# A change to a kernel

A Trainium2 kernel in Tile. Each change is traced through the code before it is run; then its result is given, and at the end why.

## The inputs

From the reference program:

~~~python
D_MODEL = 1024
BATCH = 1
SEQ = 1024
DEPTH = 1
DEC_BATCH = 8
DEC_SEQ = 8
PAST_LEN = 1024
PAGE_SIZE = 128
D_CONV = D_MODEL // 4
D_ATTN = D_MODEL - D_CONV
HEAD_DIM = 64
N_HEADS = D_ATTN // HEAD_DIM
D_IN = 2 * D_CONV + 3 * D_ATTN
CONV_A_WIDTH = 31
DILATED_GROUPS = ((128, 1), (512, 4), (2048, 16))
MAX_WINDOW = 2048
BAND_BLOCK = 128
D_FF = ((8 * D_MODEL // 3 + 255) // 256) * 256
FFN_CONV_WIDTH = 3
EPS = 1e-6
NEG_INF = -1e30
SCALE = HEAD_DIM ** -0.5
kernel_name = 'hymba_conformer_dilated_convffn_step'
_drawn_inputs = setup_inputs
def setup_inputs(seed: int = 0) -> dict:
    key = jax.random.key(seed)
    ks = jax.random.split(key, 24)
    f32 = jnp.float32
    def nrm(k, shape, scale):
        return jax.random.normal(k, shape, f32) * scale
    win = min(MAX_WINDOW, PAST_LEN)
    return {
        'x_prompt': nrm(ks[0], (BATCH, SEQ, D_MODEL), 1.0),
        'x_sample': nrm(ks[1], (DEC_BATCH, DEC_SEQ, D_MODEL), 1.0),
        'cache_k_win': nrm(ks[2], (DEPTH, DEC_BATCH, win, N_HEADS, HEAD_DIM), 1.0),
        'cache_v_win': nrm(ks[3], (DEPTH, DEC_BATCH, win, N_HEADS, HEAD_DIM), 1.0),
        'state_conv_a': nrm(ks[4], (DEPTH, DEC_BATCH, CONV_A_WIDTH - 1, D_CONV), 0.5),
        'state_conv_ffn': nrm(ks[5], (DEPTH, DEC_BATCH, FFN_CONV_WIDTH - 1, D_FF), 1.0),
        'norm_mix_g': 1.0 + nrm(ks[6], (DEPTH, D_MODEL), 0.1),
        'w_in': nrm(ks[7], (DEPTH, D_MODEL, D_IN), D_MODEL ** -0.5),
        'conv_a_w': nrm(ks[8], (DEPTH, CONV_A_WIDTH, D_CONV), CONV_A_WIDTH ** -0.5),
        'conv_a_b': nrm(ks[9], (DEPTH, D_CONV), 0.02),
        'ln_a_g': 1.0 + nrm(ks[10], (DEPTH, D_CONV), 0.1),
        'ln_a_b': nrm(ks[11], (DEPTH, D_CONV), 0.02),
        'w_out': nrm(ks[12], (DEPTH, D_CONV + D_ATTN, D_MODEL), (D_CONV + D_ATTN) ** -0.5),
        'norm_ffn_g': 1.0 + nrm(ks[13], (DEPTH, D_MODEL), 0.1),
        'w_ffn_gate': nrm(ks[14], (DEPTH, D_MODEL, D_FF), D_MODEL ** -0.5),
        'w_ffn_up': nrm(ks[15], (DEPTH, D_MODEL, D_FF), D_MODEL ** -0.5),
        'ffn_conv_w': nrm(ks[16], (DEPTH, FFN_CONV_WIDTH, D_FF), FFN_CONV_WIDTH ** -0.5),
        'ffn_conv_b': nrm(ks[17], (DEPTH, D_FF), 0.02),
        'w_ffn_down': nrm(ks[18], (DEPTH, D_FF, D_MODEL), D_FF ** -0.5),
        'norm_final_g': 1.0 + nrm(ks[19], (D_MODEL,), 0.1),
    }
def setup_inputs(seed=0):
    import zlib
    import numpy as np
    out = dict(_drawn_inputs(seed))
    spreads = {}
    factors = {'conv_a_b': 4.304, 'ln_a_b': 8.0, 'ffn_conv_b': 5.623}
    for name, (base, spread) in spreads.items():
        noise = np.random.default_rng([zlib.crc32(name.encode()), seed]).standard_normal(out[name].shape)
        drawn = base * np.exp(spread * noise) if base else spread * noise
        out[name] = __import__('jax').numpy.asarray(drawn.astype(out[name].dtype))
    for name, factor in factors.items():
        out[name] = (out[name] * factor).astype(out[name].dtype)
    return out
~~~

## The kernel

This version passes the check below. Parts that the changes do not touch are left out, as marked.

~~~python
from contextlib import ExitStack, contextmanager
import numpy as np
import concourse.bass as bass
import concourse.bacc as bacc
import concourse.tile as tile
from concourse import mybir
from concourse.bass_utils import run_bass_kernel_spmd
from concourse.masks import make_identity
F32 = mybir.dt.float32
F32R = mybir.dt.float32r
AF = mybir.ActivationFunctionType
ALU = mybir.AluOpType
PSUM = bass.MemoryType.PSUM
P = 128
D = 1024
S = 1024
B = 8
T = 8
NS = B * T
N = S + NS
KT = D // P
DC = 256
NP = 6
DFF = 2816
NF = DFF // P
CW = 31
NCACHE = 768
NKEY = NCACHE + NS
EPS = 1e-6
BIG = 1e30
LN2 = float(np.log(2.0))
CHUNKS = ((0, 384), (384, 384), (768, 320))
QSPLIT = (3, 3, 3, 3, 3, 3, 2, 2)
TAIL = ((0, 384), (384, 384), (768, 320))
CH = 384
NCH = NCACHE // CH
TB, WB, ZA, ZF, GA = 6, 6, 4, 11, 2
KB, QB, YB, HB, UB, PT = 5, 1, 7, 5, 2, 3
SBUFS = {"S": (3, 3, 2), "U": (3, 3, 1)}
NS1, PN = 4, 4
HEADS = (0, 6)
PARTS = (3, 3, 2)
PUMP, GB = 5, 1
GW = 2 + S + B * (T + 2)
SAMPLE_POS = [p for p in range(512) if p % 16 < 8] + list(range(512, 1024))
C_GMIX, C_GFFN, C_GFIN = 0, 8, 16
C_AW, C_AB, C_LG, C_LB = 24, 24 + 62, 24 + 64, 24 + 66
C_FW, C_FB = 92, 92 + 66
NPAR = C_FB + 22
def trunk_kernel(tc, xT, w_in, w_out, w_gate, w_up, w_down, par, kc, vc, sa, sf, pmask, smask,
                 yT, kT, vT, ca, cas, cf):
    nc = tc.nc
    with (
        tc.tile_pool(name="const", bufs=1) as cp,
        tc.tile_pool(name="big", bufs=TB) as tp,
        tc.tile_pool(name="w", bufs=WB) as wp,
        tc.tile_pool(name="small", bufs=4) as sp,
        tc.tile_pool(name="spill", bufs=1, space=bass.MemoryType.DRAM) as dp,
    ):
        cnt = [0]
        def nm(s):
            cnt[0] += 1
            return f"{s}_{cnt[0]}"
        zone = {}
        @contextmanager
        def zones(name, right=False):
            kw = dict(side=("right" if right else "left"), reuse_waits="tile")
            with (tc.tile_pool(name="sb" + name, bufs=1, **kw) as zone[name],
                  tc.tile_pool(name="ps" + name, bufs=1, space=PSUM, **kw) as zone[name + "ps"]):
                yield
        main = [None, 0]
        @contextmanager
        def main_zone(name, nz):
            with zones(name):
                main[:] = [name, nz]
                yield
        def bank(z, tag, bufs):
            return zone[z + "ps"].tile([P, 512], F32, tag=tag, name=nm(tag), bufs=bufs)
        def zt(z, tag, bufs, s, w=N, dt=F32):
            return zone[z].tile([P, w], dt, tag=tag, name=nm(s), bufs=bufs)
        def keep(s, w=N):
            return tp.tile([P, w], F32, tag="T", name=nm(s))
        def zbig(s, dt=F32, w=N):
            return zt(main[0], "Z", main[1], s, w, dt)
        ident = cp.tile([P, P], F32, name="ident")
        make_identity(nc, ident)
        prm = cp.tile([P, NPAR], F32, name="prm")
        nc.sync.dma_start(prm, par)
        ones = cp.tile([P, P], F32, name="ones")
        nc.vector.memset(ones, 1.0)
        onesc = cp.tile([P, P], F32, name="onesc")
        nc.vector.memset(onesc, 1.0 / DC)
        def col(c):
            return prm[:, c:c + 1]
        def load_w(src, nk, lo_eng):
            w = nk * P
            raw = wp.tile([P, w], F32, tag="W", name=nm("wr"))
            nc.sync.dma_start(raw if len(src.shape) == 2 else raw.rearrange("p (m c) -> p m c", m=src.shape[1]), src)
            hi = wp.tile([P, w], F32R, tag="W", name=nm("wh"))
            nc.scalar.activation(hi, raw, AF.Copy)
            lo = wp.tile([P, w], F32R, tag="W", name=nm("wl"))
            lo_eng.tensor_sub(lo, raw, hi.bitcast(F32))
            return hi.rearrange("p (k c) -> p k c", c=P), lo.rearrange("p (k c) -> p k c", c=P)
        def load_cache(Z, src):
            t = zt(Z, "C", SBUFS[Z][0], "cr", 4 * CH)
            nc.sync.dma_start(t, src)
            return t.rearrange("p (j s) -> p j s", j=4)
        def gemm(w, x, nk, evac, chunks=CHUNKS):
            whi, wlo = w
            for (t0, n) in chunks:
                ps = bank(*gbank[0])
                for k in range(nk):
                    xh, xl = x[k]
                    nc.tensor.matmul(ps[:, :n], whi[:, k, :], xh[:, t0:t0 + n], start=(k == 0), stop=False)
                    nc.tensor.matmul(ps[:, :n], whi[:, k, :], xl[:, t0:t0 + n], start=False, stop=False)
                    nc.tensor.matmul(ps[:, :n], wlo[:, k, :], xh[:, t0:t0 + n], start=False, stop=(k == nk - 1))
                evac(ps, t0, n)
        gbank = [("S", "g", 4)]
        rbank = [("S", "ss", 2)]
        def rstd(sq, div, new, width=N):
            ps = bank(*rbank[0])
            nt = -(-width // P)
            size = [min(P, width - i * P) for i in range(nt)]
            for i, n in enumerate(size):
                nc.tensor.matmul(ps[:n, i:i + 1], sq[:, i * P:i * P + n], ones[:, 0:1], start=True, stop=True)
            v = sp.tile([P, 9], F32, tag="rv", name=nm("rv"), bufs=2)[:, :nt]
            nc.vector.memset(v, 1.0)
            nf = width // P
            nc.vector.tensor_scalar(v[:, 0:nf], ps[:, 0:nf], 1.0 / div, EPS, op0=ALU.mult, op1=ALU.add)
            if nf < nt:
                n = size[-1]
                nc.vector.tensor_scalar(v[:n, nf:nt], ps[:n, nf:nt], 1.0 / div, EPS, op0=ALU.mult, op1=ALU.add)
            r = sp.tile([P, 9], F32, tag="rr", name=nm("rr"), bufs=2)[:, :nt]
            nc.vector.reciprocal(r, v)
            nc.scalar.activation(r, r, AF.Sqrt)
            t = sp.tile([P, 9], F32, tag="rt", name=nm("rt"), bufs=2)[:, :nt]
            nc.vector.tensor_mul(t, r, r)
            nc.vector.scalar_tensor_tensor(t, t, -0.5, v, op0=ALU.mult, op1=ALU.mult)
            nc.vector.scalar_tensor_tensor(r, t, 1.5, r, op0=ALU.add, op1=ALU.mult)
            rb = new("rb")
            for c0 in range(0, width, 512):
                pb = bank(*rbank[0])
                w = min(512, width - c0)
                for i in range(c0 // P, -(-(c0 + w) // P)):
                    n = size[i]
                    nc.tensor.transpose(pb[:, i * P - c0:i * P - c0 + n], r[:n, i:i + 1].to_broadcast([n, P]),
                                        ident[:n, :n])
                nc.scalar.activation(rb[:, c0:c0 + w], pb[:, :w], AF.Copy)
            return rb
        def sum_squares(xs, eng, new, pool=()):
            acc = new("sqa")
            nc.scalar.activation(acc, xs[0], AF.Square)
            for i, x in enumerate(xs[1:]):
                s = new("sq")
                if i + 1 in pool:
                    nc.gpsimd.tensor_mul(s, x, x)
                else:
                    nc.scalar.activation(s, x, AF.Square)
                eng.tensor_add(acc, s, acc)
            return acc
        def scaled_split(x, c):
            hi = zt(main[0], "X", 16, "xh", N, F32R)
            nc.scalar.activation(hi, x, AF.Copy, scale=c)
            lo = zt(main[0], "X", 16, "xl", N, F32R)
            nc.vector.scalar_tensor_tensor(lo, x, c, hi.bitcast(F32), op0=ALU.mult, op1=ALU.subtract)
            return hi, lo
        mixed = [dp.tile([P, N], F32, name=f"mixed{i}") for i in range(KT)]
        def load_mixed(i, raw, new):
            nc.sync.dma_start(raw, mixed[i])
            hi, lo = new("mh"), new("ml")
            nc.scalar.activation(hi, raw, AF.Copy)
            nc.vector.tensor_sub(lo, raw, hi.bitcast(F32))
            return hi, lo
        zs = zones("S", True)
        zs.__enter__()
        za = main_zone("A", ZA)
        za.__enter__()
        x0, w0 = [], []
        for k in range(KT):
            t = keep("x")
            nc.sync.dma_start(t, xT[k * P:(k + 1) * P, :])
            x0.append(t)
            if k < 2:
                w0.append(load_w(w_in[2 - 2 * k], KT, nc.gpsimd if k else nc.vector))
        h = [scaled_split(x0[k], col(C_GMIX + k)) for k in range(KT)]
        R = rstd(sum_squares(x0, nc.vector, zbig, (1, 3, 5)), D, zbig)
        def first_gemms(sg, gp, se):
            ps = [[bank("A", "g", GA), bank("A", "g", GA), bank("S", "g", 4)], [bank("S", "g", 4) for _ in CHUNKS]]
            for k in range(KT):
                xh, xl = h[k]
                for (whi, wlo), banks in zip(w0, ps):
                    for (t0, n), o in zip(CHUNKS, banks):
                        nc.tensor.matmul(o[:, :n], whi[:, k, :], xh[:, t0:t0 + n], start=(k == 0), stop=False)
                        nc.tensor.matmul(o[:, :n], whi[:, k, :], xl[:, t0:t0 + n], start=False, stop=False)
                        nc.tensor.matmul(o[:, :n], wlo[:, k, :], xh[:, t0:t0 + n], start=False, stop=(k == KT - 1))
            for (t0, n), o in zip(CHUNKS, ps[0]):
                nc.scalar.activation(sg[:, t0:t0 + n], o[:, :n], AF.Copy)
            for (t0, n), o in zip(CHUNKS, ps[1]):
                m = min(n, S - t0)
                nc.scalar.activation(gp[:, 30 + t0:30 + t0 + m], o[:, :m], AF.Copy)
                if m < n:
                    nc.scalar.activation(se[:, :, 30:30 + T], o[:, m:n].rearrange("p (b t) -> p b t", t=T), AF.Copy)
            nc.vector.tensor_mul(sg, sg, R)
            nc.scalar.activation(sg, sg, AF.Sigmoid)
            nc.vector.tensor_mul(sg, sg, R)
            nc.vector.tensor_mul(gp[:, 30:30 + S], gp[:, 30:30 + S], sg[:, :S])
            nc.vector.tensor_mul(se[:, :, 30:30 + T], se[:, :, 30:30 + T],
                                 sg[:, S:N].rearrange("p (b t) -> p b t", t=T))
        def a_branch(i):
            gp = keep("gp")
            se = sp.tile([P, B, 30 + T], F32, tag="se", name=nm("se"), bufs=2)
            nc.gpsimd.memset(gp[:, 0:30], 0.0)
            nc.sync.dma_start(se[:, :, 0:30], sa[i])
            sg = zbig("sg")
            def ev_gate(ps, t0, n):
                nc.vector.tensor_mul(sg[:, t0:t0 + n], ps[:, :n], R[:, t0:t0 + n])
                nc.scalar.activation(sg[:, t0:t0 + n], sg[:, t0:t0 + n], AF.Sigmoid)
                nc.vector.tensor_mul(sg[:, t0:t0 + n], sg[:, t0:t0 + n], R[:, t0:t0 + n])
            def ev_val(ps, t0, n):
                m = min(n, S - t0)
                nc.vector.tensor_mul(gp[:, 30 + t0:30 + t0 + m], ps[:, :m], sg[:, t0:t0 + m])
                if m < n:
                    nc.vector.tensor_mul(se[:, :, 30:30 + T], ps[:, m:n].rearrange("p (b t) -> p b t", t=T),
                                         sg[:, S:N].rearrange("p (b t) -> p b t", t=T))
            if i == 0:
                first_gemms(sg, gp, se)
            else:
                gate = load_w(w_in[2 + i], KT, nc.gpsimd)
                val = load_w(w_in[i], KT, nc.gpsimd)
                gemm(gate, h, KT, ev_gate)
                gemm(val, h, KT, ev_val)
            nc.sync.dma_start(ca[i], gp[:, S:S + 30])
            nc.sync.dma_start(cas[i], se[:, :, T:T + 30])
            acc = keep("cacc")
            def conv():
                yield from conv_steps(i, gp, se, acc)
            return acc, conv()
        def conv_steps(i, gp, se, acc):
            accs = acc[:, S:N].rearrange("p (b t) -> p b t", t=T)
            eng = nc.vector
            w0 = C_AW + CW * i
            eng.tensor_scalar(acc[:, :S], gp[:, 0:S], col(w0), col(C_AB + i), op0=ALU.mult, op1=ALU.add)
            eng.tensor_scalar(accs, se[:, :, 0:T], col(w0), col(C_AB + i), op0=ALU.mult, op1=ALU.add)
            for j in range(1, CW):
                eng.scalar_tensor_tensor(acc[:, :S], gp[:, j:j + S], col(w0 + j), acc[:, :S],
                                         op0=ALU.mult, op1=ALU.add)
                eng.scalar_tensor_tensor(accs, se[:, :, j:j + T], col(w0 + j), accs,
                                         op0=ALU.mult, op1=ALU.add)
                yield
        def a_norm(cv):
            for (t0, n) in CHUNKS:
                ps = bank(*rbank[0])
                for i in range(2):
                    nc.tensor.matmul(ps[:, :n], onesc, cv[i][:, t0:t0 + n], start=(i == 0), stop=(i == 1))
                for i in range(2):
                    nc.vector.scalar_tensor_tensor(cv[i][:, t0:t0 + n], ps[:, :n], -1.0, cv[i][:, t0:t0 + n],
                                                   op0=ALU.mult, op1=ALU.add)
            ra = rstd(sum_squares(cv, nc.vector, zbig), DC, zbig)
            for i in range(2):
                o = cv[i]
                nc.vector.scalar_tensor_tensor(o, o, col(C_LG + i), ra, op0=ALU.mult, op1=ALU.mult)
                nc.scalar.activation(o, o, AF.Silu, bias=col(C_LB + i))
                nc.sync.dma_start(mixed[i], o)
        spill = {}
        def by_class(x):
            return x[:, :S].rearrange("p (c j) -> p j c", c=4)
        def project(p, pump):
            W = [load_w(w_in[4 + 6 * c + p], KT, nc.gpsimd) for c in range(3)]
            dq = dp.tile([2, P, 2, S], F32, name=nm("dq"))
            dk = dp.tile([2, 2, 64, S], F32, name=nm("dk"))
            dv = dp.tile([2, S, P], F32, name=nm("dv"))
            if p < NS1:
                new, vn = zt("S", "new", 2, "new", 2 * NS), zt("S", "vn", 2, "vn", P)
            else:
                new, vn = cp.tile([P, 2 * NS], F32, name=nm("new")), cp.tile([P, P], F32, name=nm("vn"))
            vn = vn[:NS, :]
            spill[p] = (dq, dk, dv), new, vn
            xs = {}
            def product(c, chunks):
                if c not in xs:
                    xs[c] = keep("qkv")
                x = xs[c]
                def ev(ps, t0, n):
                    m = min(n, S - t0)
                    nc.vector.tensor_mul(by_class(x)[:, t0 // 4:(t0 + m) // 4, :],
                                         ps[:, :m].rearrange("p (j c) -> p j c", c=4),
                                         R[:, t0:t0 + m].rearrange("p (j c) -> p j c", c=4))
                    if m < n:
                        nc.vector.tensor_mul(x[:, S:N], ps[:, m:n], R[:, S:N])
                gemm(W[c], h, KT, ev, chunks)
            def split_qk(c, hi, lo, cols):
                x = xs[c][:, cols]
                if c == 0:
                    nc.scalar.activation(hi, x, AF.Copy, scale=-0.125)
                    nc.vector.scalar_tensor_tensor(lo, x, -0.125, hi.bitcast(F32), op0=ALU.mult, op1=ALU.subtract)
                else:
                    nc.scalar.activation(hi, x, AF.Copy)
                    nc.vector.tensor_sub(lo, x, hi.bitcast(F32))
            def sample_part(c):
                if c < 2:
                    nc.scalar.activation(new[:, c * NS:(c + 1) * NS], xs[c][:, S:N], AF.Copy,
                                         scale=(1.0 if c else -0.125))
                else:
                    pt = bank(*gbank[0])
                    nc.tensor.transpose(pt[:NS, :P], xs[c][:, S:N], ident)
                    nc.scalar.activation(vn, pt[:NS, :P], AF.Copy)
            def prompt_part(c):
                x = xs[c]
                if c < 2:
                    hi, lo = zbig("qkh", F32R, S), zbig("qkl", F32R, S)
                    split_qk(c, hi, lo, slice(0, S))
                if c == 0:
                    for part, t, eng in ((0, hi, nc.scalar.copy), (1, lo, nc.vector.tensor_copy)):
                        tw = zbig("qw", F32R, S)
                        eng(tw.rearrange("p (n c j) -> p n c j", c=4, j=32),
                            t.bitcast(F32).rearrange("p (c n j) -> p n c j", c=4, j=32))
                        for hd in range(2):
                            for way, u in ((0, t), (1, tw)):
                                nc.sync.dma_start(dq[hd, part * 64:part * 64 + 64, way, :],
                                                  u[hd * 64:hd * 64 + 64, :].bitcast(F32))
                elif c == 1:
                    nc.sync.dma_start(kT[p * P:(p + 1) * P, :], x)
                    for part, t in ((0, hi), (1, lo)):
                        nc.sync.dma_start(dk[:, part], t.bitcast(F32))
                else:
                    nc.sync.dma_start(vT[p * P:(p + 1) * P, :], x)
                    vs = [zbig("vs", F32R, S).rearrange("p (t c d) -> p t c d", c=2, d=64) for _ in range(2)]
                    for i0 in (0, 4):
                        pt = bank(*gbank[0])
                        for i in range(4):
                            nc.tensor.transpose(pt[:, i * P:(i + 1) * P], x[:, (i0 + i) * P:(i0 + i + 1) * P], ident)
                        for hd in range(2):
                            src = pt.rearrange("p (t c) -> p t c", c=P)[:, :, hd * 64:hd * 64 + 64]
                            nc.scalar.activation(vs[hd][:, i0:i0 + 4, 0, :], src, AF.Copy)
                            nc.vector.tensor_sub(vs[hd][:, i0:i0 + 4, 1, :], src,
                                                 vs[hd][:, i0:i0 + 4, 0, :].bitcast(F32))
                    for hd in range(2):
                        nc.sync.dma_start(dv[hd].rearrange("(t p) d -> p t d", p=P),
                                          vs[hd].rearrange("p t c d -> p t (c d)").bitcast(F32))
            for c in range(3):
                product(c, CHUNKS)
                pump()
                sample_part(c)
                prompt_part(c)
        def sample_masks(Z):
            mask = zt(Z, "smk", 1, "smk", NKEY)
            nc.sync.dma_start(mask, smask)
            z = zt(Z, "qz", 1, "qz", 3 * P)
            nc.gpsimd.memset(z, 0.0)
            return mask, z
        def sample_attention(p, Z, masks):
            mask, z = masks
            SB, PB = SBUFS[Z][1:]
            _, new, vn = spill[p]
            za, zg = z[:, :P], [z[:, (1 + g) * P:(2 + g) * P] for g in range(2)]
            for hd in range(2):
                r = slice(hd * 64, hd * 64 + 64)
                src = new[r, :NS]
                nc.vector.tensor_copy(za[r, :].rearrange("p (b c) -> p b c", c=2 * T)[:, :, hd * T:hd * T + T],
                                      src.rearrange("p (b t) -> p b t", t=T))
                for g in range(2):
                    o = 16 * g + hd * T
                    nc.vector.tensor_copy(zg[g][r, :].rearrange("p (j c) -> p j c", c=32)[:, :, o:o + T],
                                          src.rearrange("p (j g t) -> p g j t", g=2, t=T)[:, g])
            st = sp.tile([P, 4], F32, tag="sst", name=nm("sst"), bufs=2)
            y = zt(Z, "S", SB, "sy", NKEY)
            for c in range(NCH):
                ps = bank(Z, "ss", PB)
                n = CH
                first = None
                if c == NCH - 1:
                    n += NS
                    first = nc.tensor.matmul(ps[:, CH:n], za, new[:, NS:], start=True, stop=True)
                for g in range(2):
                    t = load_cache(Z, kc[p, g, c])
                    for j in range(4):
                        with ExitStack() as order:
                            if first:
                                order.enter_context(tc.issue_after(first.ins))
                            nc.tensor.matmul(ps[32 * j:32 * j + 32, :CH], zg[g][:, 32 * j:32 * j + 32], t[:, j],
                                             start=(g == 0), stop=(g == 1))
                nc.vector.tensor_tensor_reduce(out=y[:, c * CH:c * CH + n], in0=ps[:, :n],
                                               in1=mask[:, c * CH:c * CH + n], op0=ALU.add, op1=ALU.min, scale=1.0,
                                               scalar=(st[:, 0:1] if c else 3e38), accum_out=st[:, c:c + 1])
            nc.scalar.activation(y, y, AF.Exp, bias=st[:, 1:2], scale=-1.0, accum_out=st[:, 2:3])
            nc.vector.reciprocal(st[:, 3:4], st[:, 2:3])
            pT = zt(Z, "S", SB, "spt", 7 * P)
            for k0, nk in ((0, 4), (4, 3)):
                pt = bank(Z, "ss", PB)
                for k in range(nk):
                    n = min(P, NKEY - (k0 + k) * P)
                    nc.tensor.transpose(pt[:n, k * P:(k + 1) * P], y[:, (k0 + k) * P:(k0 + k) * P + n], ident)
                for (a, e, n) in ([(0, 4, P)] if k0 == 0 else [(0, 2, P), (2, 3, NS)]):
                    nc.scalar.activation(pT[:n, (k0 + a) * P:(k0 + e) * P], pt[:n, a * P:e * P], AF.Copy)
            o2 = zt(Z, "S", SB, "so", 2 * P)
            for g in range(2):
                po = bank(Z, "ss", PB)
                for j in range(4):
                    nc.tensor.matmul(po[32 * j:32 * j + 32, :P], pT[:NS, 6 * P + 32 * j:6 * P + 32 * j + 32], vn,
                                     start=True, stop=False)
                for c in range(NCH):
                    t = load_cache(Z, vc[p, g, c])
                    for k in range(CH // P):
                        i = CH // P * c + k
                        for j in range(4):
                            nc.tensor.matmul(po[32 * j:32 * j + 32, :P], pT[:, i * P + 32 * j:i * P + 32 * j + 32],
                                             t[:, j, k * P:(k + 1) * P], start=False, stop=(i == 5))
                nc.scalar.activation(o2[:, g * P:(g + 1) * P], po[:, :P], AF.Copy, scale=st[:, 3:4])
            pt = bank(Z, "ss", PB)
            for g in range(2):
                nc.tensor.transpose(pt[:, g * P:(g + 1) * P], o2[:, g * P:(g + 1) * P], ident)
            osm = sp.tile([P, NS], F32, tag="osm", name=nm("osm"), bufs=2)
            for hd in range(2):
                r = slice(hd * 64, hd * 64 + 64)
                for g in range(2):
                    src = pt[r, g * P:(g + 1) * P].rearrange("p (j c) -> p j c", j=4)
                    o = 16 * g + hd * T
                    nc.vector.tensor_copy(osm[r, :].rearrange("p (j g t) -> p g j t", g=2, t=T)[:, g],
                                          src[:, :, o:o + T])
            nc.sync.dma_start(mixed[2 + p][:, S:N], osm)
        loaded = {}
        def load_head(p, hd):
            dq, dk, dv = spill[p][0]
            q = zt("P", "Q", QB, "qs", 2 * S, F32R)
            nc.sync.dma_start(q.bitcast(F32), dq[hd].rearrange("d w s -> d (w s)"))
            ks = []
            for part in range(2):
                t = zt("P", "K", KB, "kk", S, F32R)
                for half in range(2):
                    nc.sync.dma_start(t[64 * half:64 * half + 64].bitcast(F32), dk[hd, part])
                ks.append(t)
            vf = zt("P", "K", KB, "vf", S, F32R).rearrange("p (t d) -> p t d", d=P)
            nc.sync.dma_start(vf.bitcast(F32), dv[hd].rearrange("(t p) d -> p t d", p=P))
            vw = zt("P", "K", KB, "vw", S, F32R).rearrange("p (t d) -> p t d", d=P)
            for c in range(4):
                nc.sync.dma_start(vw[32 * c:32 * c + 32].bitcast(F32),
                                  dv[hd, c * 256:c * 256 + 256].rearrange("(t p) d -> p t d", p=32))
            loaded[p, hd] = q, ks, vf, vw
        def tiny(s, w):
            n = 32 if w <= 32 else P
            return zt("P", f"tiny{n}", (8 if n == 32 else 2), s, n)[:, :w]
        def exchange(a, b, n):
            e = tiny("xe", 32 * n).rearrange("p (i g n k) -> p i g n k", i=4, g=2, k=4)
            own = pmk[:, 2 * 256 + P:]
            for g, v in enumerate((a, b)):
                nc.vector.tensor_mul(e[:, :, g], v[:, None].to_broadcast([P, 4, n, 4]),
                                     own[:, :, None, None].to_broadcast([P, 4, n, 4]))
            ps = bank("P", "s", 2)
            nc.tensor.matmul(ps[:, :32 * n], pmk[:, 2 * 256:2 * 256 + P], e.rearrange("p i g n k -> p (i g n k)"),
                             start=True, stop=True)
            f = tiny("xf", 32 * n).rearrange("p (m k) -> p m k", k=4)
            nc.vector.tensor_mul(f, ps[:, :32 * n].rearrange("p (m k) -> p m k", k=4),
                                 own[:, None].to_broadcast([P, 8 * n, 4]))
            r = tiny("xr", 8 * n)
            nc.vector.tensor_reduce(r, f, axis=mybir.AxisListType.X, op=ALU.add)
            return r.rearrange("p (i g n) -> p g n i", i=4, g=2)
        def scores(p, hd, u):
# ... lines 458 to 461 left out
            def some(jobs):
                ps = bank("P", "s", 2)
                y = zt("P", "Y", YB, "y", 512)
                o = 0
                for (qq, k, mask, n, c) in jobs:
                    for a in range(2):
                        nc.tensor.matmul(ps[:, o:o + n], qq, k[a], start=(a == 0), stop=(a == 1))
                    o += n
                o = 0
                for (qq, k, mask, n, c) in jobs:
                    nc.vector.tensor_tensor_reduce(out=y[:, o:o + n], in0=ps[:, o:o + n], in1=mask, op0=ALU.add,
                                                   op1=ALU.min, scale=1.0, scalar=3e38, accum_out=st[:, c:c + 1])
                    (near if c < 4 else far).append(y[:, o:o + n])
                    o += n
            jobs = []
            for c in range(4):
                n = P * (u + 1)
                jobs.append((q[:, c * 256 + u * P:c * 256 + u * P + P], [k[:, c * 256:c * 256 + n] for k in ks],
                             pmk[:, 512 - n:512], n, 4 + c))
            if u == 0:
                some(jobs)
            else:
                some(jobs[:2])
                some(jobs[2:])
# ... lines 486 to 498 left out
        def weighted(p, hd, u, sc, den, un):
# ... lines 500 to 524 left out
            for jobs in group:
# ... lines 526 to 536 left out
                for ts, v, dst in jobs:
# ... lines 538 to 551 left out
                    o += n
            ot = zt("P", "H", HB, "ot", 512)
            nc.scalar.activation(ot[r0, :], po[r1, :], AF.Copy)
            nc.vector.tensor_add(un[u][r0, :], po[r0, :], ot[r0, :])
        def normalise(p, den, un):
# ... lines 557 to 560 left out
            for u in range(2):
                db = zt("P", "H", HB, "db", 512).rearrange("p (k h d) -> p k h d", k=4, h=2)
                nc.vector.tensor_copy(db, dn[:, u::2].rearrange("p h k -> p k h")[:, :, :, None].to_broadcast([P, 4, 2, 64]))
                rt = bank("P", "t", PT)
                for c in range(4):
                    nc.tensor.transpose(rt[:, c * P:c * P + P], db[:, c].rearrange("p h d -> p (h d)"), ident)
                c = zt("P", "H", HB, "cat", 512)
                nc.vector.tensor_mul(c.rearrange("p (j c) -> p c j", c=4),
                                     rt.rearrange("p (c j) -> p c j", c=4), un[u].rearrange("p (c j) -> p c j", c=4))
                nc.sync.dma_start(mixed[2 + p][:, u * 512:u * 512 + 512], c)
        before = []
        def prompt_heads(i0, i1):
            for i in range(i0, i1):
                p, hd = divmod(i, 2)
                if hd == 0:
                    un = [zt("P", "un", UB, "un", 512) for _ in range(2)]
                    den = sp.tile([P, 32], F32, tag="den", name=nm("den"), bufs=2)
                    den = den.rearrange("p (g n k) -> p g n k", g=2, k=4)
                    state[p] = den, un
                for u in range(2):
                    if (p, hd) not in loaded:
                        load_head(p, hd)
                    sc = scores(p, hd, u)
                    if u == 0 and i + 1 < min(2 * NP, 2 * len(spill)):
                        load_head(*divmod(i + 1, 2))
                    finish()
                    before.append((p, hd, u, sc, *state[p]))
        state = {}
        def finish():
            for b in before:
                weighted(*b)
                if b[1:3] == (1, 1):
                    normalise(b[0], *b[4:])
            before.clear()
        cv, steps = zip(*[a_branch(i) for i in range(2)])
        steps = list(steps)
        def pump(n=PUMP):
            for _ in range(n):
                while steps:
                    try:
                        next(steps[0])
                        break
                    except StopIteration:
                        steps.pop(0)
        masks = sample_masks("S")
        for p in range(NS1):
            project(p, pump)
            sample_attention(p, "S", masks)
            if p == PN:
                pump(100)
                a_norm(cv)
        zs.__exit__(None, None, None)
        gbank[0] = rbank[0] = ("A", "g", GA)
        zp = zones("P", True)
        zp.__enter__()
        pmk = zt("P", "pmk", 1, "pmk", 2 * 256 + P + 4)
        nc.sync.dma_start(pmk, pmask)
        i = 0
        for p in range(NS1, NP):
            prompt_heads(i, HEADS[p - NS1])
            i = HEADS[p - NS1]
            project(p, pump)
            if p == PN:
                pump(100)
                a_norm(cv)
        za.__exit__(None, None, None)
        zr, zg, zu = zones("R"), zones("G"), zones("U")
        zr.__enter__()
        zg.__enter__()
        zu.__enter__()
        gbank[0] = ("G", "g", GB)
        x2 = []
        first = [0]
        def load_part(n, raw, new):
            k0 = first[0]
            first[0] += n
            return k0, [load_mixed(i, raw("mx"), new) for i in range(k0, k0 + n)]
        def out_part(k0, part):
            n = len(part)
            for m in range(KT):
                w = load_w(w_out[m, :, k0 * P:(k0 + n) * P], n, nc.gpsimd)
                if k0 == 0:
                    x2.append(keep("x2") if m >= KT - TB else zt("R", "x2", KT - TB, "x2"))
                    nc.sync.dma_start(x2[m], xT[m * P:(m + 1) * P, :])
                def ev(ps, t0, n, x=x2[m]):
                    nc.vector.tensor_add(x[:, t0:t0 + n], ps[:, :n], x[:, t0:t0 + n])
                gemm(w, part, n, ev)
        def staged(s):
            return zt("G", "XR", 1, s)
        def g_part(s):
            return zt("G", "X", 2 * max(PARTS[:-1]), s, N, F32R)
        part = load_part(PARTS[0], staged, g_part)
        masks = sample_masks("U")
        for p in range(NS1, NP):
            sample_attention(p, "U", masks)
        prompt_heads(i, 2 * NP)
        finish()
        out_part(*part)
        for n in PARTS[1:-1]:
            out_part(*load_part(n, staged, g_part))
        zu.__exit__(None, None, None)
        zg.__exit__(None, None, None)
        zp.__exit__(None, None, None)
        rbank[0] = ("F", "r", 2)
        gbank[0] = ("F", "g", 5)
        zf = main_zone("F", ZF)
        zf.__enter__()
        out_part(*load_part(PARTS[-1], zbig, lambda s: zt("F", "X", 16, s, N, F32R)))
        h2 = [scaled_split(x2[k], col(C_GFFN + k)) for k in range(KT)]
        R2 = rstd(sum_squares(x2, nc.vector, zbig), D, zbig)
        sft = zt("F", "sft", 1, "sft", NF * B * 2).rearrange("p (j b t) -> p j b t", b=B, t=2)
        nc.sync.dma_start(sft, sf)
        cfo = zt("F", "cfo", 1, "cfo", NF * 18).rearrange("p (j c) -> p j c", c=18)
        def ffn_tile(j):
            wg = load_w(w_gate[j], KT, nc.gpsimd)
            wu = load_w(w_up[j], KT, nc.gpsimd)
            gb = zbig("gb", F32, GW)
            gs = gb[:, 2 + S:GW].rearrange("p (b t) -> p b t", t=T + 2)
            nc.gpsimd.memset(gb[:, 0:2], 0.0)
            nc.gpsimd.tensor_copy(gs[:, :, 0:2], sft[:, j])
            def ev_gate(ps, t0, n):
                m = min(n, S - t0)
                nc.vector.tensor_mul(gb[:, 2 + t0:2 + t0 + m], ps[:, :m], R2[:, t0:t0 + m])
                if m < n:
                    nc.vector.tensor_mul(gs[:, :, 2:2 + T], ps[:, m:n].rearrange("p (b t) -> p b t", t=T),
                                         R2[:, S:N].rearrange("p (b t) -> p b t", t=T))
            gemm(wg, h2, KT, ev_gate)
            nc.gpsimd.tensor_copy(cfo[:, j, 0:2], gb[:, S:S + 2])
            nc.gpsimd.tensor_copy(cfo[:, j, 2:18].rearrange("p (b t) -> p b t", t=2), gs[:, :, T:T + 2])
            cvt = zbig("fc", F32, GW)
            W = GW - 2
            nc.vector.tensor_scalar(cvt[:, :W], gb[:, 0:W], col(C_FW + 3 * j), col(C_FB + j),
# ... lines 693 to 696 left out
            nc.scalar.activation(cvt[:, :W], cvt[:, :W], AF.Silu)
            u = zbig("u")
            def ev_up(ps, t0, n):
                nc.vector.tensor_mul(u[:, t0:t0 + n], ps[:, :n], R2[:, t0:t0 + n])
            gemm(wu, h2, KT, ev_up)
            nc.vector.tensor_mul(u[:, :S], u[:, :S], cvt[:, :S])
            cs = cvt[:, 2 + S:GW].rearrange("p (b t) -> p b t", t=T + 2)[:, :, 0:T]
# ... lines 704 to 710 left out
        def down(j0, act):
            nj = len(act)
            for m in range(KT):
                w = load_w(w_down[m, :, j0 * P:(j0 + nj) * P], nj, nc.gpsimd)
                def ev(ps, t0, n, x=x2[m]):
                    nc.vector.tensor_add(x[:, t0:t0 + n], ps[:, :n], x[:, t0:t0 + n])
                gemm(w, act, nj, ev)
        j0, before = 0, None
# ... lines 719 to 755 left out
        def last_norm(acc, t0, n):
            R3 = rstd(acc, D, zbig, n)[:, :n]
            for m in range(KT):
                x = x2[m][:, t0:t0 + n]
                if m % 2 == 0:
                    nc.vector.scalar_tensor_tensor(x, x, col(C_GFIN + m), R3, op0=ALU.mult, op1=ALU.mult)
                else:
                    nc.gpsimd.tensor_mul(x, x, R3)
                    nc.scalar.activation(x, x, AF.Copy, scale=col(C_GFIN + m))
                nc.sync.dma_start(yT[m * P:(m + 1) * P, t0:t0 + n], x)
# ... lines 766 to 773 left out
def _neg_log_count(delta):
    c = ((delta >= 0) & (delta <= 128)).astype(np.int64)
    c += (delta >= 0) & (delta <= 512) & (delta % 4 == 0)
    c += (delta >= 0) & (delta <= 2048) & (delta % 16 == 0)
    return np.where(c > 0, -np.log(np.maximum(c, 1).astype(np.float64)), BIG).astype(np.float32)
def _prompt_mask():
    p = np.arange(P)
    c, j = p // 32, p % 32
    near = 4 * (j[:, None] - j) + c[:, None] - c
    near = np.concatenate([near + P, near], axis=1)
    near = np.where((near >= 0) & (near <= 128), 0.0, BIG)
    e = p[:, None] + P - np.arange(2 * P)
    n = ((e >= 0) & (e <= 128)).astype(np.int64) + ((e >= 0) & (e % 4 == 0))
    far = np.where(n > 0, -np.log(np.maximum(n, 1).astype(np.float64)), BIG)
    same = j[:, None] == j
    own = c[:, None] == np.arange(4)
    return np.concatenate([near, far, same, own], axis=1).astype(np.float32)
def _sample_mask():
    t = np.arange(T)
    out = np.full((B, 2, T, NKEY), BIG, np.float32)
    out[..., :NCACHE] = _neg_log_count(1024 + t[:, None] - np.asarray(SAMPLE_POS))
    for b in range(B):
        out[b, :, :, NCACHE + b * T:NCACHE + b * T + T] = _neg_log_count(t[:, None] - t)
    return out.reshape(P, NKEY)
def kernel(**inputs):
    f = {k: np.asarray(v) for k, v in inputs.items()}
    con = np.ascontiguousarray
    def wtiles(w):
        k, m = w.shape
        return con(w.reshape(k // P, P, m // P, P).transpose(2, 1, 0, 3).reshape(m // P, P, k))
    def cols(v):
        return v.reshape(-1, P).T
# ... lines 806 to 814 left out
    ins = {
        'xT': np.concatenate([f['x_prompt'][0], f['x_sample'].reshape(NS, D)], axis=0).T,
        'w_in': wtiles(w_in), 'w_out': wtiles(f['w_out'][0]),
        'w_gate': wtiles(f['w_ffn_gate'][0]), 'w_up': wtiles(f['w_ffn_up'][0]),
        'w_down': wtiles(f['w_ffn_down'][0]),
        'par': par,
# ... lines 821 to 830 left out
    for k, a in ins.items():
        a = con(a)
        arrays["in_" + k] = a
        args.append(nc.dram_tensor("in_" + k, a.shape, mybir.dt.from_np(a.dtype), kind="ExternalInput").ap())
    for k, s in outs.items():
        args.append(nc.dram_tensor("out_" + k, s, F32, kind="ExternalOutput").ap())
# ... lines 837 to 841 left out
    order = np.arange(S) % 4 * (S // 4) + np.arange(S) // 4
# ... lines 843 to 851 left out
~~~

## The check

Each version is built for the chip and then run in the instruction-level simulator with its race detector on. The run must end, and the outputs must be finite and agree with the reference within bounds. A version can fail by a data race, a semaphore race, a deadlock, NaN or inf, wrong values, a read of memory that it has not written, or a refusal by the build. The simulator fills memory that was never written with NaN and refuses most reads of bytes that still belong to an earlier tile. Tile gives a tile its slot at its first write; tiles of one tag take their slots in the order in which the code first writes them, while other ready work may be reordered; a deadlock over slots is found when the kernel is built.

## Change 1, to the kernel above

~~~diff
--- before.py
+++ after.py
@@ -35,12 +35,13 @@
 CH = 384
 NCH = NCACHE // CH
 TB, WB, ZA, ZF, GA = 6, 6, 4, 11, 2
-KB, QB, YB, HB, UB, PT = 5, 1, 7, 5, 2, 3
+KB, QB, YB, HB, UB, PT = 5, 1, 7, 5, 2, 2
 SBUFS = {"S": (3, 3, 2), "U": (3, 3, 1)}
-NS1, PN = 4, 4
-HEADS = (0, 6)
+NS1, PN = 3, 3
+HEADS = (2,6,9)
 PARTS = (3, 3, 2)
-PUMP, GB = 5, 1
+PUMP, GB = 5, 2
+X2, X2D = 8, 2
 GW = 2 + S + B * (T + 2)
 SAMPLE_POS = [p for p in range(512) if p % 16 < 8] + list(range(512, 1024))
 C_GMIX, C_GFFN, C_GFIN = 0, 8, 16
@@ -101,21 +102,28 @@
             lo = wp.tile([P, w], F32R, tag="W", name=nm("wl"))
             lo_eng.tensor_sub(lo, raw, hi.bitcast(F32))
             return hi.rearrange("p (k c) -> p k c", c=P), lo.rearrange("p (k c) -> p k c", c=P)
+        cached = []
         def load_cache(Z, src):
             t = zt(Z, "C", SBUFS[Z][0], "cr", 4 * CH)
-            nc.sync.dma_start(t, src)
+            cached.append(nc.sync.dma_start(t, src).ins)
             return t.rearrange("p (j s) -> p j s", j=4)
-        def gemm(w, x, nk, evac, chunks=CHUNKS):
+        def gemm(w, x, nk, evac, banks=None):
             whi, wlo = w
-            for (t0, n) in chunks:
-                ps = bank(*gbank[0])
-                for k in range(nk):
-                    xh, xl = x[k]
-                    nc.tensor.matmul(ps[:, :n], whi[:, k, :], xh[:, t0:t0 + n], start=(k == 0), stop=False)
-                    nc.tensor.matmul(ps[:, :n], whi[:, k, :], xl[:, t0:t0 + n], start=False, stop=False)
-                    nc.tensor.matmul(ps[:, :n], wlo[:, k, :], xh[:, t0:t0 + n], start=False, stop=(k == nk - 1))
-                evac(ps, t0, n)
-        gbank = [("S", "g", 4)]
+            order = [(c, k) for c in range(len(CHUNKS)) for k in range(nk)]
+            if banks:
+                order = [(c, k) for k in range(nk) for c in range(len(CHUNKS))]
+            ps = {}
+            for c, k in order:
+                t0, n = CHUNKS[c]
+                if k == 0:
+                    ps[c] = bank(*(banks[c] if banks else gbank[0]))[:, :n]
+                xh, xl = x[k]
+                nc.tensor.matmul(ps[c], whi[:, k, :], xh[:, t0:t0 + n], start=(k == 0), stop=False)
+                nc.tensor.matmul(ps[c], whi[:, k, :], xl[:, t0:t0 + n], start=False, stop=False)
+                nc.tensor.matmul(ps[c], wlo[:, k, :], xh[:, t0:t0 + n], start=False, stop=(k == nk - 1))
+                if k == nk - 1:
+                    evac(ps[c], t0, n)
+        gbank = [("S", "g", 3)]
         rbank = [("S", "ss", 2)]
         def rstd(sq, div, new, width=N):
             ps = bank(*rbank[0])
@@ -185,7 +193,7 @@
         h = [scaled_split(x0[k], col(C_GMIX + k)) for k in range(KT)]
         R = rstd(sum_squares(x0, nc.vector, zbig, (1, 3, 5)), D, zbig)
         def first_gemms(sg, gp, se):
-            ps = [[bank("A", "g", GA), bank("A", "g", GA), bank("S", "g", 4)], [bank("S", "g", 4) for _ in CHUNKS]]
+            ps = [[bank("A", "g", GA), bank("A", "g", GA), bank("A", "r", 1)], [bank("S", "g", 3) for _ in CHUNKS]]
             for k in range(KT):
                 xh, xl = h[k]
                 for (whi, wlo), banks in zip(w0, ps):
@@ -266,7 +274,7 @@
             return x[:, :S].rearrange("p (c j) -> p j c", c=4)
         def project(p, pump):
             W = [load_w(w_in[4 + 6 * c + p], KT, nc.gpsimd) for c in range(3)]
-            dq = dp.tile([2, P, 2, S], F32, name=nm("dq"))
+            dq = dp.tile([2, 2, 64, S], F32, name=nm("dq"))
             dk = dp.tile([2, 2, 64, S], F32, name=nm("dk"))
             dv = dp.tile([2, S, P], F32, name=nm("dv"))
             if p < NS1:
@@ -276,7 +284,7 @@
             vn = vn[:NS, :]
             spill[p] = (dq, dk, dv), new, vn
             xs = {}
-            def product(c, chunks):
+            def product(c):
                 if c not in xs:
                     xs[c] = keep("qkv")
                 x = xs[c]
@@ -287,7 +295,8 @@
                                          R[:, t0:t0 + m].rearrange("p (j c) -> p j c", c=4))
                     if m < n:
                         nc.vector.tensor_mul(x[:, S:N], ps[:, m:n], R[:, S:N])
-                gemm(W[c], h, KT, ev, chunks)
+                last = p == NP - 1 and c == 2
+                gemm(W[c], h, KT, ev, ([("A", "g", GA)] * GA + [("A", "r", 1)]) if last else None)
             def split_qk(c, hi, lo, cols):
                 x = xs[c][:, cols]
                 if c == 0:
@@ -309,19 +318,11 @@
                 if c < 2:
                     hi, lo = zbig("qkh", F32R, S), zbig("qkl", F32R, S)
                     split_qk(c, hi, lo, slice(0, S))
-                if c == 0:
-                    for part, t, eng in ((0, hi, nc.scalar.copy), (1, lo, nc.vector.tensor_copy)):
-                        tw = zbig("qw", F32R, S)
-                        eng(tw.rearrange("p (n c j) -> p n c j", c=4, j=32),
-                            t.bitcast(F32).rearrange("p (c n j) -> p n c j", c=4, j=32))
-                        for hd in range(2):
-                            for way, u in ((0, t), (1, tw)):
-                                nc.sync.dma_start(dq[hd, part * 64:part * 64 + 64, way, :],
-                                                  u[hd * 64:hd * 64 + 64, :].bitcast(F32))
-                elif c == 1:
-                    nc.sync.dma_start(kT[p * P:(p + 1) * P, :], x)
+                if c < 2:
+                    if c:
+                        nc.sync.dma_start(kT[p * P:(p + 1) * P, :], x)
                     for part, t in ((0, hi), (1, lo)):
-                        nc.sync.dma_start(dk[:, part], t.bitcast(F32))
+                        nc.sync.dma_start((dq, dk)[c][:, part], t.bitcast(F32))
                 else:
                     nc.sync.dma_start(vT[p * P:(p + 1) * P, :], x)
                     vs = [zbig("vs", F32R, S).rearrange("p (t c d) -> p t c d", c=2, d=64) for _ in range(2)]
@@ -338,7 +339,7 @@
                         nc.sync.dma_start(dv[hd].rearrange("(t p) d -> p t d", p=P),
                                           vs[hd].rearrange("p t c d -> p t (c d)").bitcast(F32))
             for c in range(3):
-                product(c, CHUNKS)
+                product(c)
                 pump()
                 sample_part(c)
                 prompt_part(c)
@@ -422,7 +423,9 @@
         def load_head(p, hd):
             dq, dk, dv = spill[p][0]
             q = zt("P", "Q", QB, "qs", 2 * S, F32R)
-            nc.sync.dma_start(q.bitcast(F32), dq[hd].rearrange("d w s -> d (w s)"))
+            nc.sync.dma_start(q[:, :S].bitcast(F32), dq[hd].rearrange("a d s -> (a d) s"))
+            nc.gpsimd.tensor_copy(q[:, S:].rearrange("p (n c j) -> p n c j", c=4, j=32),
+                                  q[:, :S].bitcast(F32).rearrange("p (c n j) -> p n c j", c=4, j=32))
             ks = []
             for part in range(2):
                 t = zt("P", "K", KB, "kk", S, F32R)
@@ -610,7 +613,7 @@
                 pump(100)
                 a_norm(cv)
         zs.__exit__(None, None, None)
-        gbank[0] = rbank[0] = ("A", "g", GA)
+        gbank[0], rbank[0] = ("A", "g", GA), ("A", "r", 1)
         zp = zones("P", True)
         zp.__enter__()
         pmk = zt("P", "pmk", 1, "pmk", 2 * 256 + P + 4)
@@ -641,7 +644,8 @@
                 w = load_w(w_out[m, :, k0 * P:(k0 + n) * P], n, nc.gpsimd)
                 if k0 == 0:
                     x2.append(keep("x2") if m >= KT - TB else zt("R", "x2", KT - TB, "x2"))
-                    nc.sync.dma_start(x2[m], xT[m * P:(m + 1) * P, :])
+                    with tc.issue_after(cached[8 * NS1 + X2 + X2D * m]):
+                        nc.sync.dma_start(x2[m], xT[m * P:(m + 1) * P, :])
                 def ev(ps, t0, n, x=x2[m]):
                     nc.vector.tensor_add(x[:, t0:t0 + n], ps[:, :n], x[:, t0:t0 + n])
                 gemm(w, part, n, ev)
~~~

### Trace

1. The hunks in order.
 - Constants: PT 3 to 2, NS1 and PN 4 to 3, HEADS (2,6,9), GB 1 to 2, new X2=8 and X2D=2.
 - `load_cache` appends each DMA's `.ins` to `cached`.
 - `gemm` takes `banks` in place of `chunks`, with an optional k-outer order.
 - Tag "g" of zone S goes from 4 to 3 banks; `first_gemms` uses a new bank "r" in zone A.
 - DRAM tile `dq` becomes [2,2,64,S].
 - `product` loses `chunks`; the last product (p=5, c=2) uses three banks of zone A.
 - `prompt_part` drops the two `qw` tiles and stores q as it stores k.
 - `load_head` loads half of q and makes the other half with a Pool copy.
 - `rbank` becomes ("A","r",1) after zone S closes.
 - The x2 loads sit under `tc.issue_after(cached[...])`.

2. PSUM count; the Trainium skill gives 8 banks of 2 KiB per partition. With S and A open: S g 3 + S ss 2 + A g 2 + A r 1 = 8. With P and A open, the printed P tags are s 2 and t 2, and `po` in `weighted` is left out. Before, A used 2, so P had at most 6; now P is one smaller through PT and A is one larger at 3. With P, G, U open: P is one smaller, G has 2 in place of 1, U ss 1. Both sums equal the old ones. F is unchanged.

3. Does PT=2 starve anything? The printed user is `normalise`: each trip takes one `rt`, fills it with four transposes, and one `tensor_mul` reads it. Two trips need at most two slots. The uses in `weighted` are left out and remain unjudged.

4. `first_gemms` holds six banks: A g, A g, A r, and S g three times for `CHUNKS`. Counts 2, 1, 3 match the bufs exactly, and all are read by the Copy activations that follow. Each group has its own bank, so no `start` clears another's bits. The later `gemm(gate, ...)` for i=1 takes S g again after those reads.

5. "r" with one slot in `rstd`: `ps` receives nine columns and is read by two `tensor_scalar` into `v`; only then, through `r`, come the transposes into `pb`. The pb loop has widths 512, 512, 64, each read by one activation before the next first write. In `a_norm` each chunk's bank is read by two `scalar_tensor_tensor`, then replaced. No holder needs a second slot, so there is no cycle.

6. `gemm` by hand. Default order: c=0, k=0..7, then `evac`, as before. With banks: k=0 opens g, g, r for c=0,1,2; k=7 closes each and calls `evac`. Widths 384, 384, 320 fit a 512-column bank. `ps[c]` is already cut to n; the evacuators index `:m` and `m:n`, with n=320 and m=256 for the last, inside the cut. The list is `[g]*2 + [r]`, length 3 for three chunks. `a_norm` has used r earlier, at p=3, and has released it. Printed callers pass four arguments or `banks`; calls inside left-out lines are not judged.

7. q through DRAM. `dq[:, part]` has shape [2,64,S] and receives `t` of 128 rows, row hd*64+d; `dk` has the same shape and store. Reading `dq[hd]` as "(a d) s" gives row part*64+d: hi in 0..63, lo in 64..127, the rows the old `part * 64` store used. Both parts are written, so nothing unwritten is read.

8. The second half. Old: `tw` in (n c j) order from `t` in (c n j) order, stored as way 1, loaded at columns S..2S. New: `q[:, S:]` gets the same permutation of `q[:, :S]`, with c=4, n=8, j=32, so 1024 elements. Input and output bytes are disjoint. Pool may read and write SBUF. The source values were already stored as F32R, so another conversion changes nothing. Every lane stays on its partition, so the skill's warning about Pool cores reading one another's output is not met.

9. Can the copy overwrite the previous head's q, with QB=1? The DMA is the new tile's first write and waits for the old tile's release, which depends on all its readers, u=1 included. The copy reads what this DMA wrote, so it follows. The next load is written before `scores` of u=1, but that `scores` takes no Q slot and does not depend on the new load, so the wait is not circular.

10. HEADS. p=3: heads 0,1, `len(spill)`=3, preload up to head 2 (pair 1, present). p=4: heads 2..5, spill 4, preload up to 6 (pair 3, projected). p=5: heads 6,7,8, spill 5, preload 9 (pair 4, present). Afterwards heads 9..11 with spill 6. Head 9 is hd=1 and takes `state[4]` from head 8. Pair 4's `un` tile for u=0 lives across `project(5)`; UB=2, and pair 5's two are written only after pair 4 normalises in `finish`, which appends nothing to that tag. The build order holds: head 10 writes `un` through `weighted`, after that `finish`.

11. PN=3. Three projects pump 15 steps each: 45; project(3) brings 60, which is 2 × 30 steps. `pump(100)` then only exhausts the generators. In `a_norm` Z holds R, sqa, sq, rb: four, equal to ZA. After it the four T tiles of the convolution come free before x2 needs six.

12. Mixed rows. `load_part(3)` reads mixed[0..2] ahead of heads 9..11: mixed[0,1] from `a_norm`; mixed[2] from pair 0, whose `normalise` runs at the `finish` of head 2, and whose sample columns come from zone S. mixed[3..5] and [6,7] load after the final `finish`; samples 3..5 are done in U. All written first.

13. `cached` indices: each `sample_attention` appends 2×2 + 2×2 = 8. Zone S gives 24, U gives 24, total 48. Indices are 24+8+2m: 32, 34, ..., 46 at m=7, in range. Both ends are SP DMAs, and the edge points from earlier code to later. Do the cache loads depend on x2? They need C slots, freed by matmuls into U ss; those use neither T, W, G nor R. No cycle.

14. SBUF. `new` and `vn` for p=3,4,5 now sit in `cp`: +1024 bytes. With A and P open, each tile padded to 32 bytes: const 2272+3072=5344; T 26112; W 24576; A 17408+69632=87040; P 8192+20480+14336+10240+4096+2048+2592=61984; small, printed, 384+2432+64+512+256=3648. The sum is 208704 against about 212,800, leaving about 4,100. Tiles of left-out lines (such as `st`) are not seen; printed evidence shows no overflow, but this is the tightest number.

15. Weighing. No fault was followed to an end. The riskiest new access is the Pool copy into `q[:, S:]` of a single-slot tile; `nc.sync.dma_start(q[:, :S].bitcast(F32), ...)` orders it behind the old readers. The remaining doubts are the roughly 4,100 bytes left and the unseen uses of the two "t" banks. The forecast is that the version passes.

Verdict before the run: it passes the check (chance of passing: 82 in 100).

### Result

The version passed the check.

## Why change 1 passed

A near version produced NaN or inf:

~~~text
NonfiniteError: mixed2_82 has 131072 nan elements, 94.11764705882352%
~~~

From that version to this one (the hunks that bear on the fault; 10 others are left out):

~~~diff
--- before.py
+++ after.py
@@ -36,10 +36,11 @@
 NCH = NCACHE // CH
 TB, WB, ZA, ZF, GA = 6, 6, 4, 11, 2
-KB, QB, YB, HB, UB, PT = 5, 1, 7, 5, 2, 3
+KB, QB, YB, HB, UB, PT = 5, 1, 7, 5, 2, 2
 SBUFS = {"S": (3, 3, 2), "U": (3, 3, 1)}
-NS1, PN = 6, 5
-HEADS = ()
+NS1, PN = 3, 3
+HEADS = (2,6,9)
 PARTS = (3, 3, 2)
-PUMP, GB = 5, 1
+PUMP, GB = 5, 2
+X2, X2D = 8, 2
 GW = 2 + S + B * (T + 2)
 SAMPLE_POS = [p for p in range(512) if p % 16 < 8] + list(range(512, 1024))
~~~

It holds because pair 0 is normalised before `part = load_part(PARTS[0], staged, g_part)` reads `mixed[0]` to `mixed[2]`. With `NS1, PN = 3, 3` and `HEADS = (2,6,9)` the second loop runs `prompt_heads(0, 2)`, `(2, 6)` and `(6, 9)`. The `finish()` inside head 2 reaches `normalise` for pair 0, whose `nc.sync.dma_start(mixed[2 + p][:, u * 512:u * 512 + 512], c)` fills columns 0 to 1023.

The near version had `NS1, PN = 6, 5` and `HEADS = ()`. `range(6, 6)` is empty and `i` stays 0, so all 12 heads run in `prompt_heads(i, 2 * NP)`, which the code places after `load_part`. Of `mixed[2 + p]`, only `[:, S:N]` had been written by then. The message fits: 131072 = 128 × 1024, and 1024/1088 = 94.1176%; the 64 sample columns were finite.

The deciding rule is how Tile tracks dependencies: they follow the order in which the code issues accesses, so a load issued before its store makes the store wait. The NaN fill comes from the check.

The older passing kernel was protected by `HEADS = (0, 6)`: heads 0 to 5 ran before the load.

On a chip. No chip run of this version is shown, and a pass in the simulator leaves that open.

The trace in hindsight. The forecast was right. Step 12 decided it: it put pair 0's `normalise` at the `finish` of head 2, ahead of the load of `mixed[2]`, and step 10 supplied the head ranges. The recounts agree: cache indices 32 to 46 of 48, 60 conv steps, and 208704 bytes printed with about 4,100 left. Steps 2, 3, 6 and 14 rested partly on left-out lines (`po` and "t" in `weighted`, unseen `gemm` callers, `st`). The pass settles for the simulator and the build the two doubts named in step 15: the space left and the two "t" banks.

To carry over. When a schedule constant moves work between loops, list for each DRAM scratch tile which call writes every column range, and check that the call stands before the first load in code order.
